# A change to a kernel

A Trainium2 kernel in raw Bass. Each change is traced through the code before it is run; then its result is given, and at the end why.

## The inputs

From the reference program:

~~~python
D_MODEL = 1024
BATCH = 1
SEQ = 256
DEPTH = 2
D_FF = 2816
EPS = 1e-6
NSA_HEADS = 8
NSA_KV_GROUPS = 2
HEAD_DIM = 64
NSA_WIDTH = NSA_HEADS * HEAD_DIM
KV_WIDTH = NSA_KV_GROUPS * HEAD_DIM
CMP_BLOCK = 32
CMP_STRIDE = 16
CMP_HIDDEN = 128
SLC_BLOCK = 64
RATIO = SLC_BLOCK // CMP_STRIDE
SLC_TOP_N = 16
WINDOW = 512
Q_BLOCK = 128
FORCE_BONUS = 1e4
CONV_WIDTH = 512
CONV_K = 3
IN_SIZES = (NSA_WIDTH, 3 * NSA_HEADS, KV_WIDTH, KV_WIDTH, KV_WIDTH, KV_WIDTH,
            KV_WIDTH, KV_WIDTH, CONV_WIDTH, CONV_WIDTH, CONV_WIDTH)
IN_COLS = sum(IN_SIZES)
IN_SPLITS = tuple(int(s) for s in np.cumsum(IN_SIZES)[:-1])
MIX_OUT = NSA_WIDTH + CONV_WIDTH
RWKV_HEAD = 64
RWKV_HEADS = D_MODEL // RWKV_HEAD
DECAY_LORA = 64
AAA_LORA = 64
GATE_LORA = 128
LNX_EPS = 64e-5
DEPTH_2 = 1
MEM_LEN = 256
SSD_HEADS = 16
SSD_HEAD_DIM = 64
SSD_INNER = SSD_HEADS * SSD_HEAD_DIM
SSD_GROUPS = 4
SSD_STATE = 128
SSD_CONV = 4
SSD_CHUNK = 128
ATT_HEADS = 16
ATT_HEAD_DIM = 64
KV_RANK = 256
def setup_inputs(seed=0):
    out = dict(first_inputs(seed))
    for name, value in second_inputs(seed + 1).items():
        if name != "x":
            out[name + "_2"] = value
    for name, value in third_inputs(seed + 2).items():
        if name != "x":
            out[name + "_3"] = value
    return out
def setup_inputs(seed=0):
    import zlib
    import numpy as np
    out = dict(_drawn_inputs(seed))
    spreads = {}
    factors = {'gla_b_gate_3': 3.42, 'gla_norm_3': 35.028, 'kv_norm_3': 23.006, 'swa_sinks_3': 64.0}
    for name, (base, spread) in spreads.items():
        noise = np.random.default_rng([zlib.crc32(name.encode()), seed]).standard_normal(out[name].shape)
        drawn = base * np.exp(spread * noise) if base else spread * noise
        out[name] = __import__('jax').numpy.asarray(drawn.astype(out[name].dtype))
    for name, factor in factors.items():
        out[name] = (out[name] * factor).astype(out[name].dtype)
    return out
~~~

## The kernel

This version passes the check below. Parts that the changes do not touch are left out, as marked.

~~~python
import itertools
from contextlib import ExitStack
import numpy as np
import concourse.bass as bass
from concourse import mybir
P = 128
D = 1024
FF = 2816
NF = FF // P
T1 = 256
T3 = 272
W3 = 320
# ... lines 13 to 33 left out
COLS, NCOL = table(
# ... lines 35 to 84 left out
    cos, sin, turn = np.ones((P, T3), np.float32), np.zeros((P, T3), np.float32), np.zeros((P, P), np.float32)
# ... lines 86 to 97 left out
def bc(ap, *shape):
    full = list(ap.shape) + list(shape)
    for _ in shape:
        ap = ap.unsqueeze(len(ap.shape))
    return ap.broadcast_to(full)
# ... lines 103 to 110 left out
class Line:
    def __init__(self, e, own):
        self.e, self.own, self.n, self.top = e, own, 0, {}
    def wait_ge(self, h, v):
        if self.top.get(id(h), 0) < v:
            self.top[id(h)] = v
            self.e.wait_ge(h, v)
    def mark(self, inst):
        inst.then_inc(self.own, 1)
        self.n += 1
    def turn(self):
        self.wait_ge(self.own, self.n)
    def tt(self, o, a, b, op):
        return self.e.tensor_tensor(o, a, b, op)
    def ts(self, o, a, s1, s2, op0, op1=None):
        if s2 is None:
            return self.e.tensor_scalar(o, a, s1, None, op0)
        return self.e.tensor_scalar(o, a, s1, s2, op0, op1)
    def stt(self, o, a, s, b, op0, op1):
        return self.e.scalar_tensor_tensor(o, a, s, b, op0, op1)
    def cp(self, o, a):
        return self.e.tensor_copy(o, a)
# ... lines 133 to 136 left out
    def act(self, o, a, f, **kw):
        return self.e.activation(o, a, f, **kw)
    def mm(self, o, a, b, first=True, final=True, loose=False):
        return self.e.matmul(o, a, b, start=first, stop=final, skip_group_check=loose)
# ... lines 141 to 146 left out
def p3(ap, k):
    return ap.rearrange("p (k t) -> p k t", k=k)
class Weights:
    def __init__(self, K):
        self.K, self.units = K, []
# ... lines 152 to 158 left out
        self.his, self.before, self.last = [], [], {}
# ... lines 160 to 184 left out
    def hi(self, act, upto):
        for w in range(self.at_act, min(upto, len(self.units))):
            act.wait_ge(self.landed[w % NRAW], 16 * (w // NRAW + 1))
            if self.before[w] is not None:
                act.wait_ge(*self.used(self.before[w]))
            r = w % NRAW * UNIT
            act.act(self.views(w)[0], self.raw[:, r:r + UNIT], ACT.Copy).then_inc(self.cvh, 1)
            self.at_act = w + 1
# ... lines 193 to 195 left out
        hi, lo = self.views(w)
        return e.tt(lo, self.raw[:, r:r + UNIT], hi.bitcast(F32), ALU.subtract)
    def lo(self, dve, upto):
        for w in range(self.at_dve, min(upto, len(self.units))):
            if w % 3 != 2:
                self.low(dve, w).then_inc(self.cvl, 1)
            self.at_dve = w + 1
    def lo_pool(self, pool, upto):
        for w in range(self.at_pool, min(upto, len(self.units))):
            if w % 3 == 2:
                self.low(pool, w).then_inc(self.cvp, 1)
            self.at_pool = w + 1
# ... lines 208 to 214 left out
class K:
# ... lines 216 to 220 left out
        self.W = Weights(self)
        self.par, self.parat = self.place("par", NPAR * SLOT)
        self.cst, self.cols, self.rows = [self.place(n, w)[0] for n, w in
                                          (("cst", NCST), ("cols", NCOL + P), ("rows", NROW))]
        self.xT = p3(self.place("xT", 8 * T3)[0][:, :], 8)
        h, at = self.place("hT_hi", 8 * T3)
        l, lat = self.place("hT_lo", 8 * T3)
        self.Hf, self.Lf = p3(h[:, :], 8), p3(l[:, :], 8)
# ... lines 229 to 233 left out
        self.sq, self.sqR = p3(self.sq_[:, :], 8), {
            T1: self.even("sqr", at, 8, T1), T3: p3(self.alias("sqr3", at, 8 * T3)[:, :], 8)}
        self.rstd = p3(self.place("rstd", 3 * T3)[0][:, :], 3)
# ... lines 237 to 240 left out
        self.banks = ctx.enter_context(nc.psum_tensor("ps", [P, 8, 512], F32))
        self.ps = [self.banks[:, i, :] for i in range(8)]
# ... lines 243 to 280 left out
    def own(self, name, n):
        i, self.nown = self.nown, self.nown + 1
        if i == len(self.owns):
            self.owns.append(name)
        return self.sig(self.owns[i], n)
# ... lines 286 to 298 left out
class Enter:
    def __init__(self, K):
        self.K = K
# ... lines 302 to 304 left out
    def sp(self, sp):
        K, W = self.K, self.K.W
        W.load(sp, 0, 1)
        sp.e.dma_start(K.cols[:, 0:8], K.d["cols"][:, 0:8]).then_inc(self.cg, 16)
        for i in range(4):
            sp.e.dma_start(K.xT[:, 2 * i:2 * i + 2, 0:T1],
                           p3(K.d["x"], 8)[:, 2 * i:2 * i + 2, :]).then_inc(self.xl[i], 16)
        W.load(sp, 1, 4)
        sp.e.dma_start(K.cst[:, 0:NEAR], K.d["cst"][:, 0:NEAR]).then_inc(self.cl, 16)
        sp.e.dma_start(K.cols[:, 8:], K.d["cols"][:, 8:]).then_inc(self.cl, 16)
        W.load(sp, 4)
    def gains(self):
# ... lines 317 to 319 left out
    def all(self, e):
        e.wait_ge(*self.gains())
        e.wait_ge(*self.loaded())
    def tables(self, pool):
        K, late = self.K, self.asked
# ... lines 325 to 328 left out
        pool.e.dma_start(K.rows[:, :], K.d["rows"].broadcast_to([P, NROW])).then_inc(self.c2, 16)
    def have(self, e):
        e.wait_ge(self.c2, 32)
# ... lines 332 to 339 left out
class Store:
    def __init__(self, K, prev):
        self.K, self.prev, self.ol = K, prev, K.sem("out")
    def pe(self, pe):
        pass
    def act(self, act):
        for k in range(8):
            self.prev.upd_act(act, k)
# ... lines 348 to 352 left out
    def sp(self, sp):
        for k in range(8):
            sp.wait_ge(*self.prev.x(k))
            sp.e.dma_start(self.K.out[k], self.K.xT[:, k, 0:T1]).then_inc(self.ol, 16)
        sp.wait_ge(self.ol, 128)
class Norm:
    def __init__(self, K, T, mult, add, bank, sq=None):
        self.K, self.T, self.mult, self.add, self.bank = K, T, mult, add, bank
        self.sq = K.sq if sq is None else sq
        self.sum, self.var, self.rs, self.spr = [K.sig(n, 1) for n in ("nsum", "nvar", "nrs", "nspr")]
# ... lines 363 to 365 left out
    def sums(self, pe, parts, first=True, final=True):
        K, ps = self.K, self.K.ps[self.bank]
        last = len(parts) - 1
        for i, (k, ready) in enumerate(parts):
            pe.wait_ge(*ready)
            for m, c, n in tiles(self.T):
                t = pe.mm(ps[0:n, m:m + 1], self.sq[:, k, c:c + n], K.ones[:, 0:1], first and i == 0 and m == 0,
                          final and i == last, True)
        if final:
            t.then_inc(self.sum.h, 1)
    def variance(self, dve, over=None, then=None):
        ps = self.K.ps[self.bank]
        dve.wait_ge(*self.sum(0))
        for n, a, b in self.parts:
            r, p = self.r[0:n, a:b], ps[0:n, a:b]
            if over is None:
                t = dve.ts(r, p, self.mult, self.add, ALU.mult, ALU.add)
            else:
                dve.turn()
                t = dve.stt(r, p, self.mult, over[0:n, a:b], ALU.mult, ALU.add)
        t.then_inc(self.var.h, 1)
        if then is not None:
            for n, a, b in self.parts:
                dve.mark(dve.ts(then[0][0:n, a:b], ps[0:n, a:b], self.mult * then[1], self.add * then[1], ALU.mult, ALU.add))
    def power(self, pool):
        half = self.K.c("half")
        pool.wait_ge(*self.var(0))
        for n, a, b in self.parts:
            t = pool.tt(self.r[0:n, a:b], self.r[0:n, a:b], half[0:n, :].broadcast_to([n, b - a]), ALU.pow)
        t.then_inc(self.rs.h, 1)
    def spread(self, pe):
        K = self.K
        pe.wait_ge(*self.rs(0))
        for m, c, n in tiles(self.T):
            t = pe.mm(self.out[:, c:c + n], self.r[0:n, m:m + 1].broadcast_to([n, P]), K.ident[0:n, 0:n])
        t.then_inc(self.spr.h, 1)
class RmsExit:
    BANK = 6
    COPIED = (3, 5)
    def __init__(self, K, T, down, gain, j, half, over=None, sq=None):
        self.K, self.T, self.down, self.over = K, T, down, over
        self.sq = K.sq if sq is None else sq
        self.gain = lambda k: K.col(gain, j * 8 + k)
        f = 4.0 if half else 1.0
        self.norm = Norm(K, T, f / D, f * 1e-6, self.BANK, self.sq)
        self.y, self.ya, self.ysq, self.pr, self.xu = [
            K.sig(*a) for a in (("y", 6), ("ycopy", 2), ("ysq", 8), ("pair", 1), ("xu", 8))]
    def pe(self, pe):
        K, more = self.K, self.T == T3
        pe.wait_ge(*self.y(0))
        self.norm.sums(pe, [(0, self.pr(0)), (7, self.ysq(7))])
        K.hold(pe, 3, 6 if more else 4)
        self.norm.spread(pe)
        K.hold(pe, 3, 5)
    def act(self, act):
        K, T = self.K, self.T
        for n in range(8):
            act.wait_ge(*self.down.bank(n))
            act.act(self.sq[:, n, 0:T], self.down.ps(n)[:, 0:T], ACT.Square).then_inc(self.ysq.h, 1)
            if n in self.COPIED:
                act.act(K.yT[:, n, 0:T], self.down.ps(n)[:, 0:T], ACT.Copy).then_inc(self.ya.h, 1)
            if n in (1, 4):
                self.K.W.hi(act, self.down.upto(4 + n // 4))
# ... lines 429 to 431 left out
    def dve(self, dve):
        K, T = self.K, self.T
        for n in range(8):
            if n == 6:
                dve.wait_ge(*self.ysq(6))
                dve.turn()
                self.added(dve, 0, 6).then_inc(self.pr.h, 1)
# ... lines 439 to 445 left out
            if n not in self.COPIED:
                dve.cp(K.yT[:, n, 0:T], self.down.ps(n)[:, 0:T]).then_inc(self.y.h, 1)
# ... lines 448 to 460 left out
        K, T = self.K, self.T
# ... lines 462 to 470 left out
class LayerExit:
    def __init__(self, K, T, down, n, half):
        self.K, self.T, self.down, self.n = K, T, down, n
        self.f = 2.0 if half else 1.0
        self.norm = Norm(K, T, 1.0 / D, self.f * self.f * 1e-5, 6)
        self.y, self.mn, self.yc, self.ysq, self.pr = [
            K.sig(*a) for a in (("y", 8), ("mean", 1), ("yc", 8), ("ysq", 8), ("pair", 3))]
# ... lines 478 to 480 left out
        K, T = self.K, self.T
# ... lines 482 to 488 left out
    def pe(self, pe):
        K = self.K
        self.means(pe)
        K.hold(pe, 3, 7)
        for part, first, final, n in ((0, True, False, 2), (1, False, False, 2), (2, False, False, 1), (3, False, False, 0),
                                      (4, False, True, 4)):
            self.norm.sums(pe, self.squares()[part:part + 1], first, final)
            K.hold(pe, 3, n)
        self.norm.spread(pe)
        K.hold(pe, 3, 6)
    def act(self, act):
        K, T = self.K, self.T
        K.W.hi(act, self.down.upto(5))
        for k in range(8):
            act.wait_ge(*self.yc(k))
            act.act(K.sq[:, k, 0:T], K.yT[:, k, 0:T], ACT.Square).then_inc(self.ysq.h, 1)
    def dve(self, dve):
        K, T = self.K, self.T
# ... lines 507 to 514 left out
        for k in range(8):
            y = K.yT[:, k, 0:T]
            dve.stt(y, self.mean[:, 0:T], -1.0 / D, y, ALU.mult, ALU.add).then_inc(self.yc.h, 1)
            if k in (3, 5, 7):
                i = k - 3
                dve.wait_ge(*self.ysq(i + 1))
                dve.tt(K.sq[:, i, 0:T], K.sq[:, i, 0:T], K.sq[:, i + 1, 0:T], ALU.add).then_inc(self.pr.h, 1)
# ... lines 522 to 528 left out
        K, T = self.K, self.T
# ... lines 530 to 532 left out
    def upd_dve(self, dve, k):
        K, T = self.K, self.T
        dve.wait_ge(*self.norm.spr(0))
        y = K.yT[:, k, 0:T]
        dve.stt(y, y, K.col(f"ln{self.n}_g_2", k), self.norm.out, ALU.mult, ALU.mult).then_inc(self.yn.h, 1)
    def upd_pool(self, pool):
        pass
class Lazy:
    def __init__(self, K, T, prev, gain, j, kept=True, led=False, bank=4):
        self.K, self.T, self.prev, self.led = K, T, prev, led
# ... lines 543 to 545 left out
        self.hh, self.hl, self.sq, self.pr = [K.sig(*a) for a in (("hh", 8), ("hl", 8), ("sq", 8), ("pair", 1))]
        if kept:
            self.rs = K.sig("rstd", 1)
        self.norm = Norm(K, T, 1.0 / D, 1e-6, bank)
        self.start = isinstance(prev, Enter)
        self.var, self.after = K.small[:, 0:3], 4e-6
    def act(self, act):
        K, T = self.K, self.T
        if self.start:
            act.wait_ge(*K.enter.gains())
            for k in range(8):
                self.high(act, k)
            K.W.hi(act, 4)
            K.enter.all(act)
            for k in range(8):
                self.square(act, k)
            return
        self.prev.upd_act(act, 0)
        for k in range(8):
            if k < 7:
                self.prev.upd_act(act, k + 1)
            self.high(act, k)
            self.square(act, k)
    def high(self, act, k):
        act.wait_ge(*self.prev.x(k))
        act.act(self.X[0][:, k, 0:self.T], self.K.xT[:, k, 0:self.T], ACT.Copy, scale=self.gain(k)).then_inc(self.hh.h, 1)
    def square(self, act, k):
        act.act(self.K.sq[:, k, 0:self.T], self.K.xT[:, k, 0:self.T], ACT.Square).then_inc(self.sq.h, 1)
    def dve(self, dve):
        K, T = self.K, self.T
        if self.start:
            dve.wait_ge(*K.enter.gains())
# ... lines 578 to 587 left out
        if not self.led:
            self.variance(dve)
    def low(self, dve, k):
        K, T = self.K, self.T
        dve.stt(self.X[1][:, k, 0:T], K.xT[:, k, 0:T], self.gain(k), self.X[0][:, k, 0:T].bitcast(F32),
                ALU.mult, ALU.subtract).then_inc(self.hl.h, 1)
    def variance(self, dve):
        K, T = self.K, self.T
        for k, j in ((0, 1), (2, 3), (4, 5), (0, 2), (6, 7), (4, 6), (0, 4)):
            if j % 2:
                dve.wait_ge(*self.sq(j))
            else:
                dve.turn()
            t = dve.tt(K.sq[:, k, 0:T], K.sq[:, k, 0:T], K.sq[:, j, 0:T], ALU.add)
# ... lines 602 to 608 stand in the diff
        act.wait_ge(*self.norm.spr(0))
        act.act(self.K.rstd[:, 2, 0:self.norm.T], self.norm.out, ACT.Copy).then_inc(self.rs.h, 1)
    def root(self, pool):
        self.norm.power(pool)
class Again(Lazy):
    def __init__(self, K, T, lead, gain, j):
        self.K, self.T, self.prev, self.lead = K, T, lead, lead
        self.X = K.X[T]
        self.gain = lambda k: K.col(gain, j * 8 + k)
        self.hh, self.hl, self.rs = [K.sig(*a) for a in (("hh", 8), ("hl", 8), ("rstd", 1))]
        self.norm, self.start = lead.entry.norm, False
    def act(self, act):
        for k in range(8):
            act.wait_ge(*self.lead.done(max(k, 1)))
            self.high(act, k)
        self.lead.empty(act)
    def dve(self, dve):
# ... lines 626 to 628 left out
        self.lead.entry.variance(dve)
    def pool(self, pool):
        pass
    def root(self, pool):
        self.lead.turned(pool, self.rs)
class Split:
    AHEAD = 3
    def __init__(self, K, T, prev):
        self.K, self.T, self.prev = K, T, prev
        self.hh, self.hl = K.sig("hh", 8), K.sig("hl", 8)
    def act(self, act):
        K, T = self.K, self.T
        self.prev.upd_act(act, 0)
        for k in range(8):
            if k < 7:
                self.prev.upd_act(act, k + 1)
            act.wait_ge(*self.prev.x(k))
            act.act(K.X[T][0][:, k, 0:T], K.xT[:, k, 0:T], ACT.Copy).then_inc(self.hh.h, 1)
    def dve(self, dve):
        K, T = self.K, self.T
# ... lines 649 to 659 left out
class Full:
    def __init__(self, K, T, prev, gain, j=0, parts=True):
        self.K, self.T, self.prev, self.parts = K, T, prev, parts
        self.gain = lambda k: K.col(gain, j * 8 + k)
        self.sq, self.wh = K.sig("sq", 8), K.sig("whole", 8)
        if parts:
            self.hh, self.hl = K.sig("hh", 8), K.sig("hl", 8)
        self.norm = Norm(K, T, 1.0 / D, 1e-6, 4)
    def pe(self, pe):
        for k in range(8):
            self.norm.sums(pe, [(k, self.sq(k))], k == 0, k == 7)
            self.K.hold(pe, 3, 4 if k == 7 else 2 if self.T == T1 else 1)
        self.norm.spread(pe)
        self.K.hold(pe, 3, 4)
    def act(self, act):
        K, T = self.K, self.T
        for k in range(8):
            self.prev.upd_act(act, k)
            act.wait_ge(*self.prev.x(k))
            act.act(K.sq[:, k, 0:T], K.xT[:, k, 0:T], ACT.Square).then_inc(self.sq.h, 1)
        for k in range(8 * self.parts):
            act.wait_ge(*self.wh(k))
            act.act(K.X[T][0][:, k, 0:T], K.sq[:, k, 0:T], ACT.Copy).then_inc(self.hh.h, 1)
    def dve(self, dve):
        K, T = self.K, self.T
# ... lines 685 to 702 left out
    def __init__(self, K, T, name, src, nk, ready, free=None, spare=()):
        self.K, self.T, self.src, self.nk, self.ready, self.free = K, T, src, nk, ready, free
        self.u = K.W.add(*[K.d[name][j] for j in range(nk)], spare=spare, at=range(nk - len(spare), nk))
        self.after = self.u + nk
# ... lines 707 to 713 left out
    def bank(self, n):
        return self.fin(n) if n < 7 else self.K.W.used(self.u + self.nk - 1)
    def pe(self, pe):
        K, T, nk = self.K, self.T, self.nk
        ends = nk > 8
        groups = [range(3)] * ends + [(k,) for k in range(3 * ends, nk - 3)] + [range(nk - 3, nk)]
        for ks in groups:
# ... lines 721 to 732 left out
    def act(self, act):
        for k in range(self.nk - 3):
            self.K.W.hi(act, min(self.u + k + self.ahead, self.upto(3)))
# ... lines 736 to 741 left out
class Ffn:
    def __init__(self, K, T, wg, wu, wd, entry, exit_):
        self.K, self.T, self.entry = K, T, entry
# ... lines 745 to 757 left out
        K, T = self.K, self.T
# ... lines 759 to 771 left out
        K, T = self.K, self.T
# ... lines 773 to 776 left out
    def pe(self, pe):
        K, T = self.K, self.T
# ... lines 779 to 794 left out
        for j in range(2, NF):
# ... lines 796 to 799 left out
            if j == 2 and self.lazy:
                if lead:
                    pe.wait_ge(*self.entry.rs(0))
# ... lines 803 to 812 left out
        K, T, W, u = self.K, self.T, self.K.W, self.u
# ... lines 814 to 836 left out
    def dve(self, dve):
        K, T, W, u = self.K, self.T, self.K.W, self.u
        self.entry.dve(dve)
        W.lo(dve, u + 8)
        if self.lazy:
            dve.wait_ge(*self.entry.rs(0))
        for j in range(NF):
# ... lines 844 to 846 left out
            if self.lazy:
                dve.tt(tmp, g[:, 0:T], K.rstd[:, 2, 0:T], ALU.mult).then_inc(self.gsc.h, 1)
# ... lines 849 to 862 left out
        K, W, u = self.K, self.K.W, self.u
# ... lines 864 to 879 left out
class Evacs:
    def __init__(self, K, who):
        self.who = who
        self.by = {"A": K.sig("eva", who.count("A")), "D": K.sig("evd", who.count("D"))}
    def __call__(self, i):
        return self.by[self.who[i]](self.who[:i].count(self.who[i]))
    def h(self, i):
        return self.by[self.who[i]].h
class Param:
    def __init__(self, K, slot, *loads):
        self.K, self.slot, self.loads = K, slot, loads
        self.name = f"par{slot}"
        K.count[self.name] = K.count.get(self.name, 0) + 16 * len(loads)
        self.v = K.count[self.name]
    def view(self, i=0):
        off, w, p0, p1, _ = self.loads[i]
        return self.K.par[p0:p1, self.slot * SLOT + off:self.slot * SLOT + off + w]
    def load(self, pool):
        for i, (_, _, _, _, src) in enumerate(self.loads):
            pool.e.dma_start(self.view(i), src).then_inc(self.K.sem(self.name), 16)
    def have(self):
        return self.K.sem(self.name), self.v
class Mixer:
    def lin(self, pe, u, ps, src, T, ready=None):
        W = self.K.W
# ... lines 905 to 911 left out
        W = self.K.W
# ... lines 913 to 921 left out
                if k == 7:
                    t.then_inc(W.done, 1)
class Nsa(Mixer):
# ... lines 925 to 930 stand in the diff
        self.qT = buf(4 * T1, 4, T1)
        self.kD = {s: buf(2 * T1, 2, T1) for s in ("ks", "kw")}
        self.kp = [buf(2 * T1, 2, T1) for _ in range(2)]
        self.V = buf(2 * T1, 2, T1)
        self.gate = buf(2 * 24, 2, 8, 3)
        self.z = buf(4 * 258, 4, 258)
        self.cb = buf(4 * T1, 4, T1)
# ... lines 938 to 941 left out
        self.S = buf(16 * T1, 8, 2, T1)
# ... lines 943 to 945 left out
        self.PC = buf(16 * P, 2, 8, P)
        self.mix = (K.sqR[T1], K.over("nsal", K.start(K.pos[0], PHASE), 8, T1))
# ... lines 948 to 957 stand in the diff
            K.sig(n, 8) for n in ("scores", "rowmax", "exps", "probs", "turned", "pta", "pv", "oh", "ol")]
        self.down = Down(K, T1, "nsa_out", self.mix, 8, lambda k: self.ol(4 + k) if k < 4 else self.chl(k - 4), spare=spare)
        self.exit = exit_(self.down)
        self.next = len(K.W.units)
# ... lines 962 to 981 stand in the diff
            if j in (11, 14):
                self.compressed(pe, (11, 14).index(j))
# ... lines 984 to 1006 left out
        self.exit.pe(pe)
    def hidden(self, pe, s):
# ... lines 1009 to 1014 stand in the diff
            t = pe.mm(self.K.ps[6][:, 0:30], w1[:, j, :], self.E[:, s, j], j == 0, j == 15)
        t.then_inc(self.c1.h, 1)
    def compressed(self, pe, s):
        K = self.K
        w2 = K.cols[:, NCOL:NCOL + P]
# ... lines 1020 to 1026 left out
    def scores(self, pe, w):
        K, m, u = self.K, w // 4, w % 4
# ... lines 1029 to 1035 left out
        for r in range(2):
            o = 64 * r
            q = self.qT[o:o + 64, u, m * P:(m + 1) * P]
# ... lines 1039 to 1042 left out
    def few(self, pe):
        K = self.K
        pe.wait_ge(*self.gs(0))
# ... lines 1046 to 1064 left out
    def turn(self, pe, w):
        K, m, u = self.K, w // 4, w % 4
        pe.wait_ge(*self.pr(w))
        if w:
            pe.wait_ge(*self.pta(w - 1))
        else:
            pe.wait_ge(*self.fc(3))
        K.hold(pe, 5, 2)
        for r in range(2):
            h, b = 2 * u + r, K.ps[5 + r]
            for x in range(2):
                for c in range(m + 1):
                    at = (x * (m + 1) + c) * P
                    t = pe.tr(b[:, at:at + P], self.S[:, h, x, c * P:(c + 1) * P], K.ident)
        t.then_inc(self.tr.h, 1)
    def values(self, pe, w):
        K, m, u = self.K, w // 4, w % 4
# ... lines 1082 to 1085 left out
        for r in range(2):
            h = 2 * u + r
            out = self.out(w)[64 * r:64 * r + 64, :]
            for x in range(2):
                for c in range(m + 1):
                    pe.mm(out, self.V[:, c, x * P + gr * 64:x * P + gr * 64 + 64], self.PT[:, w % 2 * 2 + r, x * (m + 1) + c, :],
                          x == 0 and c == 0, False)
            t = pe.mm(out, self.vc2[0:15, gr, :], self.PC[0:15, m, h, :], False, True)
        t.then_inc(self.pv.h, 1)
    def out(self, w):
        return self.K.ps[(7, 4)[w % 2]][:, 0:P]
# ... lines 1097 to 1119 stand in the diff
                act.wait_ge(*self.c1(s))
                act.act(self.hid[:, s, :, 0:15], ps[6][:, 0:30].rearrange("p (g n) -> p g n", g=2),
                        ACT.Gelu_apprx_tanh).then_inc(self.c1g.h, 1)
# ... lines 1123 to 1168 left out
    def dve(self, dve):
        K, W, ps, ev = self.K, self.K.W, self.K.ps, self.ev
# ... lines 1171 to 1195 stand in the diff
                self.few_max(dve)
            if j == 21:
# ... lines 1198 to 1216 left out
    def blocks(self, dve, s):
        K = self.K
        pe_at = COLS["l0_cmp_pe_" + "kv"[s]][0]
# ... lines 1220 to 1226 left out
        K = self.K
# ... lines 1228 to 1235 left out
    def conv(self, dve, c, p):
        K, z, t = self.K, self.z, self.K.tmp[:, c, 0:T1]
# ... lines 1238 to 1247 left out
        dve.tt(t, t, self.cb[:, c, :], ALU.mult).then_inc(self.cvt.h, 1)
# ... lines 1249 to 1254 left out
    def few_max(self, dve):
        K = self.K
# ... lines 1257 to 1268 left out
        dve.tt(s, s, bc(self.mx3, 15), ALU.subtract).then_inc(self.fx.h, 1)
    def few_probs(self, dve):
# ... lines 1271 to 1278 left out
        dve.wait_ge(*self.gs(0))
        dve.mark(dve.tt(den, den, self.gate[:, :, :, 0], ALU.mult))
        dve.turn()
        dve.tt(s, s, bc(den, 15), ALU.mult).then_inc(self.fp.h, 1)
    def rowmax(self, dve, w):
        K, m, u = self.K, w // 4, w % 4
# ... lines 1285 to 1297 left out
    def probs(self, dve, w):
# ... lines 1299 to 1305 left out
        dve.mark(dve.tt(d22, d22, self.gate[:, m, 2 * u:2 * u + 2, 1:3], ALU.mult))
        dve.turn()
        for r in range(2):
            h = 2 * u + r
            for x in range(2):
                s = self.S[:, h, x, 0:nk]
                t = dve.ts(s, s, den[:, 2 * r + x:2 * r + x + 1], None, ALU.mult)
        t.then_inc(self.pr.h, 1)
    def pool(self, pool):
        W = self.K.W
        pool.wait_ge(*self.K.enter.loaded())
        self.K.enter.tables(pool)
# ... lines 1318 to 1326 stand in the diff
        self.exit.pool(pool)
        W.lo_pool(pool, self.next + 5)
class Rwkv(Mixer):
    C0 = float(np.exp(np.float64(-0.5)))
    EVERY, HOPS, NB, NS = 5, 23, 8, 5
    def __init__(self, K, entry, exit_):
        K.begin()
        self.K, self.entry = K, entry
# ... lines 1335 to 1340 left out
        self.pg = Param(K, 1, (0, 1024, 0, P, d["l1_w_g2"]), row("l1_r_k", 1024))
# ... lines 1342 to 1344 left out
        W = 12288
# ... lines 1346 to 1350 left out
        hf, lf, y, sq, tmp = [flat(v) for v in (K.Hf, K.Lf, K.yT, K.sq, K.tmp)]
# ... lines 1352 to 1367 left out
        self.var = [s[:, 96 + 8 * i:100 + 8 * i] for i in range(2)]
# ... lines 1369 to 1374 left out
        self.kq, self.ks, self.kn, self.kr, self.kd, self.kp = [sg(*a) for a in (
            ("kk", 2), ("kksq", 2), ("kkn", 1), ("kkr", 1), ("keys", 2), ("keysp", 1))]
# ... lines 1377 to 1418 left out
        K, W = self.K, self.K.W
# ... lines 1420 to 1436 left out
    def pe(self, pe):
        K, ps = self.K, self.K.ps
# ... lines 1439 to 1442 left out
        pe.wait_ge(*self.p1.have())
# ... lines 1444 to 1452 left out
        pe.wait_ge(*self.p2.have())
# ... lines 1454 to 1474 left out
    def pe_hop(self, pe, i, s):
        K, ps = self.K, self.K.ps
# ... lines 1477 to 1514 left out
        elif s == 3:
# ... lines 1516 to 1521 left out
            if i == 0:
                pe.wait_ge(*self.pg.have())
            pe.mm(ps[1][:, 0:256], self.lT[:, 2, m * P:(m + 1) * P], self.pg.view(0)[:, cs]).then_inc(self.gt.h, 1)
# ... lines 1525 to 1617 left out
    def act(self, act):
        W = self.K.W
# ... lines 1620 to 1635 left out
        for e in range(8):
            j, m, h = 1 - e // 4, e // 2 % 2, e % 2
            act.wait_ge(*self.l2(e))
            act.act((self.lw, self.a)[j][:, m, h * 512:(h + 1) * 512], self.sbank(e)[:, :],
                    ACT.Sigmoid).then_inc(self.sg.h, 1)
            W.hi(act, self.u + e + 22)
            if e < 2:
                act.wait_ge(*self.kq(e))
                act.act(self.sc[:, e, :], self.kk[:, e, :], ACT.Square).then_inc(self.ks.h, 1)
# ... lines 1645 to 1662 left out
    def act_hop(self, act, i, s):
        K, ps, C0 = self.K, self.K.ps, self.C0
        ln, sl = i % 2, i % self.NS
        if s == 0:
# ... lines 1667 to 1673 left out
            act.act(self.pc[sl], ps[1][:, 256:260].rearrange("p (u c) -> p u c", u=2), ACT.Exp,
                    scale=-C0).then_inc(self.xe.h, 1)
# ... lines 1676 to 1680 left out
        elif s == 3:
            act.wait_ge(*self.gt(i))
            act.act(self.reg(self.lw, i), ps[1][:, 0:256], ACT.Copy).then_inc(self.ge.h, 1)
        elif s in (14, 17):
# ... lines 1685 to 1692 left out
        elif s in (15, 18):
# ... lines 1694 to 1696 left out
            act.act(self.compact(self.kk, i)[q], self.Sb(i, 0)[q, 256:512].rearrange("p (x j) -> p x j", x=4), ACT.Copy,
                    scale=-1.0).then_inc(self.ue.h, 1)
# ... lines 1699 to 1706 left out
    def dve(self, dve):
        K, W, T = self.K, self.K.W, T1
# ... lines 1709 to 1714 left out
        dve.ts(xx[:, :, 0:1], h[:, :, 0:1], -1.0, None, ALU.mult).then_inc(self.one.h, 1)
# ... lines 1716 to 1745 left out
        K, q = self.K, n % 8
# ... lines 1747 to 1751 left out
        K, q = self.K, n % 8
        hi, lo = self.xm[n // 8]
# ... lines 1754 to 1757 left out
    def evac_dve(self, dve, n, dst):
        for m in range(2):
            dve.wait_ge(*self.projected(n, 2 * m))
            dve.cp(dst[:, m, 0:512], self.K.ps[4 * (n > 0) + 2 * m][:, :]).then_inc(self.ed.h, 1)
    def keys(self, dve):
        W = self.K.W
# ... lines 1764 to 1796 left out
    def dve_hop(self, dve, i, s):
        K, ps = self.K, self.K.ps
# ... lines 1799 to 1846 left out
        elif s in (16, 19):
# ... lines 1848 to 1863 left out
        elif s == 20:
            var = self.var[ln]
# ... lines 1866 to 1890 left out
        W = self.K.W
# ... lines 1892 to 1911 left out
    def pool_hop(self, pool, i, s):
        K = self.K
# ... lines 1914 to 1941 left out
        elif s == 20:
# ... lines 1943 to 1950 left out
            var = self.var[ln]
# ... lines 1952 to 1961 left out
class Hybrid(Mixer):
    def __init__(self, K, entry, exit_):
        K.begin()
        K.hybrid = self
        self.K, self.entry = K, entry
        d, sg = K.d, K.own
        self.pt = Param(K, 0, (0, 256, 0, P, d["tokw"]), (256, 512, 0, P, d["kidx"]))
        cols = [("xbc", 16), ("z_2", 8), ("g_ssd", 8), ("ckv", 2), ("qidx", 8)]
# ... lines 1970 to 2034 left out
    def bank(self, j):
        return self.K.ps[j % 4 if j < 16 else j % 2]
    def gbank(self, x):
        return self.K.ps[6 if x == 1 else 7]
    def pe(self, pe):
        K, W, ps, ev = self.K, self.K.W, self.K.ps, self.ev
        self.first(pe, self.u, ps[0:4], K.X[T1], T1, self.entry.hh, self.entry.hl)
        tw, kw = [p3(self.pt.view(i), 8) for i in range(2)]
# ... lines 2043 to 2255 left out
    def turn(self, pe, w):
        K, m, u = self.K, w // 8, w % 8
        if w == 0:
            K.hold(pe, 4, 8)
        pe.wait_ge(*self.pr(w))
        if w > 1:
            pe.wait_ge(*self.pta(w - 2))
        else:
            pe.wait_ge(*self.uve(w))
        K.hold(pe, 4 + w % 2, 2 * (w > 5))
        for r in range(2):
            for c in range(m + 1):
                at = (r * (m + 1) + c) * P
                t = pe.tr(K.ps[4 + w % 2][:, at:at + P], self.S[:, w % 4, r, c * P:(c + 1) * P], K.ident)
        t.then_inc(self.tr.h, 1)
# ... lines 2271 to 2412 left out
    def gate(self, act, x):
# ... lines 2414 to 2646 left out
    def rowmax(self, dve, w):
# ... lines 2648 to 2650 left out
        S = self.S[:, w % 4, :, 0:nk]
# ... lines 2652 to 2725 left out
    def bank(self, j):
        return self.K.ps[2 + j % 4 if j < 8 else j % 2]
# ... lines 2728 to 2775 left out
    def turn(self, pe, w):
        pe.wait_ge(*self.pr(w))
        if w > 1:
            pe.wait_ge(*self.pta(w - 2))
        for c in range(2):
            t = pe.tr(self.K.ps[w % 2][:, c * P:(c + 1) * P], self.S[:, w, c * P:(c + 1) * P], self.K.ident)
        t.then_inc(self.tr.h, 1)
# ... lines 2783 to 2907 left out
    def pe(self, pe):
        pass
    def act(self, act):
        pass
# ... lines 2912 to 2931 left out
class Gla(Mixer):
# ... lines 2933 to 2971 left out
    def pe(self, pe):
# ... lines 2973 to 2975 left out
        wl, wg = p3(self.pl.view(0), 8), self.pl.view(1)
# ... lines 2977 to 3141 left out
    def scaled(self, act, h):
        act.wait_ge(*self.orr(h))
        for m in range(2):
            t = act.act(self.oS[h % 2][:, m, :], self.obank(h)[:, m * 256:m * 256 + 256], ACT.Copy,
                        scale=self.r[h][:, m:m + 1])
# ... lines 3147 to 3265 left out
    def variance(self, dve, h):
        dve.wait_ge(*self.om(h))
        if h > 1:
            dve.wait_ge(*self.ot(h - 2))
        dve.cp(self.oS[h % 2][0:16, 2, :], self.K.ps[3][0:16, 0:256]).then_inc(self.ob.h, 1)
        dve.wait_ge(*self.oq(h))
        for n, a, b in ((P, 0, 2), (16, 2, 3)):
            r = self.r[h][0:n, a:b]
            t = dve.stt(r, r, 1.0 / 256, self.entry.var[0:n, a:b], ALU.mult, ALU.add)
        t.then_inc(self.ov.h, 1)
    def last(self, dve, h):
        o = self.oS[h % 2][0:16, 2, :]
        dve.wait_ge(*self.orr(h))
        dve.ts(o, o, self.r[h][0:16, 2:3], None, ALU.mult).then_inc(self.osd.h, 1)
# ... lines 3280 to 3293 left out
    def pool(self, pool):
# ... lines 3295 to 3300 left out
        gains = K.cols[:, self.gains:self.gains + 8]
        pool.wait_ge(*self.pl.have())
        pool.tt(wl, wl, bc(gains, 16), ALU.mult).then_inc(self.wf.h, 1)
# ... lines 3304 to 3312 left out
    def root(self, pool, h):
        r, half = self.r[h], self.K.c("half")
        pool.wait_ge(*self.ov(h))
        for n, a, b in ((P, 0, 2), (16, 2, 3)):
            t = pool.tt(r[0:n, a:b], r[0:n, a:b], half[0:n, :].broadcast_to([n, b - a]), ALU.pow)
        t.then_inc(self.orr.h, 1)
# ... lines 3319 to 3322 left out
    def pe(self, pe, j, src, bank):
        pe.wait_ge(*self.qs(j))
        pe.mm(bank[:, 0:self.T], self.K.c("turn"), src).then_inc(self.rm.h, 1)
# ... lines 3326 to 3333 left out
class Shared(Mixer):
# ... lines 3335 to 3350 left out
    def pe(self, pe):
        K, W, T = self.K, self.K.W, T3
        for k in range(8):
            pe.wait_ge(*self.entry.hl(k))
            for i in range(4):
                W.need(pe, self.u + i)
                t = pe.mm3(K.ps[2 + i][:, 0:T], W.col(self.u + i, k), [x[:, k, 0:T] for x in K.X["kv"]], k == 0, k == 7)
                if k == 7:
                    t.then_inc(W.done, 1)
            if k < 7:
                t.then_inc(self.kd.h, 1)
# ... lines 3362 to 3382 left out
    def act(self, act):
        self.entry.act(act)
# ... lines 3385 to 3388 left out
    def kept(self, act):
        K, r = self.K, self.entry.norm.r
        act.wait_ge(*self.entry.norm.rs(0))
        act.wait_ge(*self.tv(0))
        act.act(self.V[0:16, 2, :], K.ps[5][0:16, 0:256], ACT.Copy, scale=r[0:16, 2:3]).then_inc(self.v0.h, 1)
# ... lines 3394 to 3396 left out
        act.act(self.V[32:48, 2, :], self.V[0:16, 2, :], ACT.Copy).then_inc(self.va.h, 1)
    def dve(self, dve):
        self.entry.dve(dve)
    def keys(self, dve, rs):
        K, ps = self.K, self.K.ps
        K.enter.have(dve)
        dve.wait_ge(*rs(0))
        dve.tt(self.sin, K.c("sin"), K.rstd[:, 2, 0:T3], ALU.mult).then_inc(self.ts.h, 1)
        dve.wait_ge(*self.ts(0))
# ... lines 3406 to 3421 left out
    def turned(self, pool, rs):
        pool.wait_ge(*rs(0))
        pool.tt(self.cos, self.K.c("cos"), self.K.rstd[:, 2, 0:T3], ALU.mult).then_inc(self.tc.h, 1)
# ... lines 3425 to 3435 left out
class Swa(Mixer):
# ... lines 3437 to 3513 left out
    def turn(self, pe, w):
        b = self.K.ps[4]
        pe.wait_ge(*self.pr(w))
        if w:
            pe.wait_ge(*self.pta(w - 1))
        else:
            pe.wait_ge(*self.tb(0))
        self.K.hold(pe, 4, 2 if w > 8 else 1)
        for r in range(2):
            pe.tr(b[:, r * P:(r + 1) * P], self.row(w)[:, 176 * r:176 * r + P], self.K.ident)
        t = pe.tr(b[0:48, 256:384], self.row(w)[:, P:176], self.K.ident)
        t.then_inc(self.tr.h, 1)
# ... lines 3526 to 3572 left out
    def query(self, act, j, bank):
# ... lines 3574 to 3576 left out
        act.act(self.qs[:, j % 4, :], bank[:, 0:T1], ACT.Copy, scale=0.125).then_inc(self.rope.qs.h, 1)
# ... lines 3578 to 3617 left out
    def rotated(self, dve, j):
        t1, t2 = self.t1[:, j % 4, :], self.t2[:, j % 2, :]
        self.rope.dve(dve, j, t2, self.product(j), self.sin)
        dve.tt(self.qT[:, j, :], t1, t2, ALU.add).then_inc(self.rq.h, 1)
# ... lines 3622 to 3628 left out
    def rowmax(self, dve, w):
        K, m = self.K, w % 2
        mx, _ = self.st[w]
        S = self.row(w)
# ... lines 3633 to 3643 left out
    def probs(self, dve, w):
# ... lines 3645 to 3649 left out
        dve.tt(s, s, bc(den, 144), ALU.mult).then_inc(self.pr.h, 1)
    def pool(self, pool):
# ... lines 3652 to 3657 left out
        rows = self.S[:, 0:16 * 304].rearrange("p (u m c) -> p m u c", m=2, c=304)
# ... lines 3659 to 3678 left out
        W.lo_pool(pool, self.next + 5)
def build(K, stages):
# ... lines 3681 to 3685 left out
    def rms(gain, j, half, scaled, sq=None):
        return lambda down: RmsExit(K, K.T, down, gain, j, half, K.small[:, 0:3] if scaled else None, sq)
    def layer(n, half):
        return lambda down: LayerExit(K, K.T, down, n, half)
    def ffn1(prev, n):
        return Ffn(K, T1, n + "_w_gate", n + "_w_up", n + "_w_down", Lazy(K, T1, prev, n + "_pre_g", 0),
                   rms(n + "_post_g", 0, True, True))
    def ffn2(prev, n, ln):
        return Ffn(K, T1, n + "_w_gate_2", n + "_w_up_2", n + "_w_out_2", Split(K, T1, prev), layer(ln, True))
    def ffn3(prev, a, b):
        entry = Again if isinstance(prev, Shared) else Lazy
        T = K.T = T1 if a else T3
        return Ffn(K, T, f"g3_{a}{b}", f"u3_{a}{b}", f"d3_{a}{b}", entry(K, T, prev, "norm_gains_3", a * 6 + 4 * b),
# ... lines 3699 to 3705 stand in the diff
        lambda p: ffn1(p, "l1_ffn2"),
        lambda p: ffn2(p, "ffn1", 1),
# ... lines 3708 to 3712 left out
        lambda p: Gla(K, Lazy(K, T3, p, "norm_gains_3", 2, bank=6), rms("norm_gains_3", 3, False, False, K.Hf)),
        lambda p: ffn3(p, 0, 1),
        lambda p: Shared(K, Lazy(K, T3, p, "kv_norm_3", 0, False, True, 6)),
        lambda p: ffn3(p, 1, 0),
        lambda p: Swa(K, Lazy(K, T1, p, "norm_gains_3", 8, False), rms("norm_gains_3", 9, False, False, K.Hf)),
# ... lines 3718 to 3722 left out
def program(nc, arrays, stages):
    d = {n: nc.dram_tensor("in_" + n, a.shape, F32, kind="ExternalInput").ap() for n, a in arrays.items()}
    out = nc.dram_tensor("out_0", (D // P, P, T1), F32, kind="ExternalOutput").ap()
# ... lines 3726 to 3778 left out
def layout(v):
    d = {"x": tiled(v["x"][0]), "cst": constants(), "meta_tokens_3": tiled(v["meta_tokens_3"])}
    cols = np.zeros((P, NCOL + P), np.float32)
# ... lines 3782 to 3855 left out
~~~

## The check

Each version is built for the chip and then run in the instruction-level simulator with its race detector on. The run must end, and the outputs must be finite and agree with the reference within bounds. A version can fail by a data race, a semaphore race, a deadlock, NaN or inf, wrong values, a read of memory that it has not written, or a refusal by the build. The simulator fills memory that was never written with NaN and refuses most reads of bytes that still belong to an earlier tile.

## Change 1, to the kernel above

~~~diff
--- before.py
+++ after.py
@@ -602,7 +602,7 @@
             if (k, j) != (0, 4):
                 dve.mark(t)
         t.then_inc(self.pr.h, 1)
-        self.norm.variance(dve, then=(self.var, self.after))
+        self.norm.variance(dve, then=self.after and (self.var, self.after))
     def pool(self, pool):
         self.prev.upd_pool(pool)
     def scale(self, act):
@@ -925,6 +925,7 @@
     def __init__(self, K, entry, exit_):
         K.begin()
         self.K, self.entry = K, entry
+        entry.after = None
         d = K.d
         self.u = K.W.add(*[d["nsa_in"][j] for j in range(20)], *[d["nsa_v"][j] for j in range(2)])
         buf = K.carve(0)
@@ -948,10 +949,12 @@
         buf(2048 + ROW // 4)
         self.pg = Param(K, 0, (0, 192, 0, P, d["nsa_g"]))
         self.pw = [Param(K, 1, (0, SLOT, 0, P, d["cmp_w1_k"])), Param(K, 0, (0, SLOT, 0, P, d["cmp_w1_v"]))]
-        self.ev = Evacs(K, "AAAADDAAAAAADDDDDDDDDD")
+        self.ev = Evacs(K, "D" * 22)
         self.fs, self.fx, self.fe, self.fp, self.ft = [K.own(n, 1) for n in ("few", "fewmax", "fewexp", "fewpr", "fewtr")]
         self.fc = K.own("fewkept", 4)
-        self.gt, self.gs = K.own("gate", 1), K.own("gsig", 1)
+        self.gt, self.gs, self.wf = K.own("gate", 1), K.own("gsig", 1), K.own("gainfold", 1)
+        self.gains = COLS["l0_mix_pre_g"][0]
+        self.r1, self.r2 = K.rstd[:, 2, 0:T1], K.rstd[:, 0, 0:T1]
         self.cE, self.c1, self.c1g, self.c2, self.ckv = [K.own(n, 2) for n in ("cE", "c1", "c1g", "c2", "ckv")]
         self.cvt, self.chh, self.chl = [K.own(n, 4) for n in ("cvt", "chh", "chl")]
         self.sc, self.mx, self.ex, self.pr, self.tr, self.pta, self.pv, self.oh, self.ol = [
@@ -962,20 +965,22 @@
         self.st = [(K.small[:, 64 * u:64 * u + 4], K.small[:, 64 * u + 16:64 * u + 20]) for u in range(4)]
         self.mx3, self.den3 = [K.small[:, at:at + 16].rearrange("p (m h) -> p m h", m=2) for at in (320, 336)]
     def bank(self, j):
-        return self.K.ps[j % 4]
+        return self.K.ps[j + 1 if j in (4, 5) else j % 4]
     def pe(self, pe):
         K, W, ps, ev = self.K, self.K.W, self.K.ps, self.ev
         src = K.X[T1]
-        self.entry.pe(pe)
         self.first(pe, self.u, ps[0:4], src, T1, self.entry.hh, self.entry.hl)
+        self.entry.norm.sums(pe, [(0, self.entry.pr(0))])
         wg = p3(self.pg.view(), 8)
-        pe.wait_ge(*self.pg.have())
+        pe.wait_ge(*self.wf(0))
         for m in range(2):
             for k in range(8):
-                t = pe.mm(ps[4][:, m * 24:m * 24 + 24], K.sq[:, k, m * P:(m + 1) * P], wg[:, k, :], k == 0, k == 7)
+                t = pe.mm(ps[4][:, m * 24:m * 24 + 24], K.xT[:, k, m * P:(m + 1) * P], wg[:, k, :], k == 0, k == 7)
         t.then_inc(self.gt.h, 1)
+        self.entry.norm.spread(pe)
         for j in range(4, 20):
-            pe.wait_ge(*ev(j - 4))
+            if j > 5:
+                pe.wait_ge(*ev(j - 8 if j in (8, 9) else j - 4))
             self.lin(pe, self.u + j, self.bank(j), src, T1)
             if j in (9, 12):
                 self.hidden(pe, (9, 12).index(j))
@@ -1009,6 +1014,7 @@
         w1 = self.pw[s].view().rearrange("p (j n) -> p j n", j=16)
         pe.wait_ge(*self.pw[s].have())
         pe.wait_ge(*self.cE(s))
+        pe.wait_ge(*self.ev(5))
         if s:
             pe.wait_ge(*self.c1g(0))
         for j in range(16):
@@ -1097,23 +1103,15 @@
     def act(self, act):
         K, W, ps, ev = self.K, self.K.W, self.K.ps, self.ev
         self.entry.act(act)
-        for j in range(22):
+        W.hi(act, self.u + 7)
+        self.entry.scale(act)
+        act.wait_ge(*self.gt(0))
+        for m in range(2):
+            t = act.act(self.gate[:, m].rearrange("p b c -> p (b c)"), ps[4][:, m * 24:m * 24 + 24], ACT.Sigmoid,
+                        scale=self.entry.norm.r[:, m:m + 1])
+        t.then_inc(self.gs.h, 1)
+        for j in range(4, 22):
             act.wait_ge(*W.used(self.u + j))
-            p = self.bank(j)
-            if j < 4:
-                act.act(self.qT[:, j, :], p[:, 0:T1], ACT.Copy, scale=0.125).then_inc(ev.h(j), 1)
-            elif j in (6, 7):
-                for i in range(2):
-                    rows, k = p[64 * i:64 * i + 64, 0:T1], self.kD[("ks", "kw")[j - 6]]
-                    act.act(k[0:64, i, :], rows, ACT.Copy)
-                    t = act.act(k[64:128, i, :], rows, ACT.Copy)
-                t.then_inc(ev.h(j), 1)
-            elif 8 <= j < 12:
-                act.act(self.cb[:, j - 8, :], p[:, 0:T1], ACT.Copy).then_inc(ev.h(j), 1)
-            if j == 1:
-                act.wait_ge(*self.gt(0))
-                act.act(self.gate.rearrange("p a b c -> p (a b c)"), ps[4][:, 0:48],
-                        ACT.Sigmoid).then_inc(self.gs.h, 1)
             W.hi(act, self.u + j + 6)
             if j in (10, 13):
                 s = (10, 13).index(j)
@@ -1171,25 +1169,40 @@
         self.entry.dve(dve)
         K.enter.have(dve)
         dve.mark(dve.e.memset(self.z[:, :, 0:2], 0.0))
-        dve.wait_ge(*self.gt(0))
+        W.lo(dve, self.u + 6)
+        dve.wait_ge(*self.entry.rs(0))
+        dve.mark(dve.tt(self.r2, self.r1, self.r1, ALU.mult))
         for j in range(22):
             dve.wait_ge(*W.used(self.u + j))
             p = self.bank(j)
-            if j in (4, 5):
+            if j < 4:
+                dve.stt(self.qT[:, j, :], p[:, 0:T1], 0.125, self.r1, ALU.mult, ALU.mult).then_inc(ev.h(j), 1)
+            elif j in (4, 5):
                 k = self.kp[j - 4]
                 for i in range(2):
-                    rows = p[64 * i:64 * i + 64, :]
-                    dve.cp(k[0:64, i, 0:T1], rows[:, 0:T1])
-                    t = dve.cp(k[64:128, i, 0:T1 - 1], rows[:, 1:T1])
+                    rows, r = p[64 * i:64 * i + 64, :], self.r1[64 * i:64 * i + 64, :]
+                    dve.tt(k[0:64, i, 0:T1], rows[:, 0:T1], r, ALU.mult)
+                    t = dve.tt(k[64:128, i, 0:T1 - 1], rows[:, 1:T1], r[:, 1:T1], ALU.mult)
                 t.then_inc(ev.h(j), 1)
                 self.blocks(dve, j - 4)
+            elif j in (6, 7):
+                k = self.kD[("ks", "kw")[j - 6]]
+                for i in range(2):
+                    rows, r = p[64 * i:64 * i + 64, 0:T1], self.r1[64 * i:64 * i + 64, :]
+                    dve.tt(k[0:64, i, :], rows, r, ALU.mult)
+                    t = dve.tt(k[64:128, i, :], rows, r, ALU.mult)
+                t.then_inc(ev.h(j), 1)
+            elif 8 <= j < 12:
+                dve.tt(self.cb[:, j - 8, :], p[:, 0:T1], self.r1, ALU.mult).then_inc(ev.h(j), 1)
             elif 12 <= j < 16:
-                dve.cp(self.z[:, j - 12, 2:258], p[:, 0:T1]).then_inc(ev.h(j), 1)
+                dve.turn()
+                dve.tt(self.z[:, j - 12, 2:258], p[:, 0:T1], self.r2, ALU.mult).then_inc(ev.h(j), 1)
             elif 16 <= j < 20:
                 self.conv(dve, j - 16, p)
             elif j == 21:
                 for m in range(2):
-                    dve.cp(self.V[:, m, :], ps[m][:, 0:256]).then_inc(ev.h(20 + m), 1)
+                    dve.ts(self.V[:, m, :], ps[m][:, 0:256], self.entry.norm.r[:, m:m + 1], None,
+                           ALU.mult).then_inc(ev.h(20 + m), 1)
             if j > 16:
                 self.conv_lo(dve, j - 17)
             if j == 19:
@@ -1318,9 +1331,14 @@
         self.pg.load(pool)
         self.pw[0].load(pool)
         self.entry.pool(pool)
-        for j in range(22):
+        wg = p3(self.pg.view(), 8)
+        pool.wait_ge(*self.pg.have())
+        pool.tt(wg, wg, bc(self.K.cols[:, self.gains:self.gains + 8], 24), ALU.mult).then_inc(self.wf.h, 1)
+        W.lo_pool(pool, self.u + 6)
+        self.entry.root(pool)
+        for j in range(4, 22):
             W.lo_pool(pool, self.u + j + 6)
-            if j == 2:
+            if j == 4:
                 pool.wait_ge(*self.gt(0))
                 self.pw[1].load(pool)
         self.down.pool(pool)
@@ -3699,7 +3717,7 @@
                    rms("norm_gains_3", a * 6 + 4 * b + 1, True, True))
     plan = [
         lambda p: ffn1(p, "l0_ffn1"),
-        lambda p: Nsa(K, Full(K, T1, p, "l0_mix_pre_g"), rms("l0_mix_post_g", 0, False, False, K.Hf)),
+        lambda p: Nsa(K, Lazy(K, T1, p, "l0_mix_pre_g", 0, bank=6), rms("l0_mix_post_g", 0, False, False, K.Hf)),
         lambda p: ffn1(p, "l0_ffn2"),
         lambda p: ffn1(p, "l1_ffn1"),
         lambda p: Rwkv(K, Full(K, T1, p, "l1_mix_pre_g", parts=False), rms("l1_mix_post_g", 0, False, False)),
~~~

### Trace

1. The diff, hunk by hunk.
   - `Lazy.variance`: `then` becomes None when `self.after` is None.
   - `Nsa.__init__`: `entry.after = None`; all 22 evacuations are now on DVE; new `wf`, `gains`, `r1 = K.rstd[:, 2]`, `r2 = K.rstd[:, 0]`.
   - `bank(j)`: j=4 goes to ps[5], j=5 to ps[6], the rest to j%4.
   - PE: sums after `first`, gate from `K.xT`, then spread; new `ev` indices.
   - `hidden`: adds a wait on `ev(5)` for ps[6].
   - ACT: `W.hi(u+7)`, `scale`, gate sigmoid per m; evacuations removed.
   - DVE: `W.lo(u+6)`, wait on `rs`, r2, scaled evacuations.
   - Pool: folds gains into wg, `lo_pool(u+6)`, `root`, loop from 4.
   - Plan: `Full` (bank 4) becomes `Lazy` with bank=6.

2. Algebra. X now holds x·gain, without the row rstd.
   - q: `0.125 * p * r1`. ks/kw: p·r1. kp: rows·r, and the shifted half uses `rows[:, 1:T1]` with `r[:, 1:T1]`, both 255 wide.
   - V has tokens on partitions and takes `norm.r[:, m:m+1]`; the gate does likewise, as an ACT scale.
   - Convolution: cb gets r1. z gets r2 = r1², and p of j=16..19 stays unscaled, so the product z·p carries r² if `conv` multiplies them. Its inner lines are left out, but its call receives raw `p` and its last line multiplies by cb. The factors fit.
   - The gate uses raw xT, so its gain must come from wg; `pool.tt(wg, wg, bc(cols, 24))` has shape [P,8,24] on both sides, in SBUF, legal for GPSIMD.

3. Start-up order. PE `first` needs hh, hl and units u..u+3. ACT gives hh and sq in `entry.act`; DVE gives hl and then `pr`. The previous phase prepares units past its end: the same pattern as `self.next + 5` in the pool lines. PE sums wait on `pr(0)` and raise `norm.sum`; DVE variance raises var; Pool does wg, `lo_pool`, then power, raising `norm.rs`; PE waits `wf` for the gate, then `norm.rs` in spread, and raises spr; ACT `scale` waits spr and raises `entry.rs`; DVE waits `entry.rs`. Could this cycle? `W.hi(act, u+7)` precedes `scale`, and may wait for the predecessor of u+6 to be used. If that is u, PE finishes it in `first`, which needs only hh, hl and earlier conversions. Pool's `lo_pool(u+6)` needs hi conversions issued before `scale`. No cycle shows.

4. Later weight conversion. At j=6 PE needs u+6: its hi is in `W.hi(u+7)`; its lo comes in a loop on Pool (`u+j+6` = u+10), or on DVE by its hidden loop lines. PE completes u+4 without any `ev` wait, since j=4 and 5 skip it. Closed for Pool and ACT; the DVE loop line is left out and unchanged.

5. Banks and `ev`. j=6 writes ps[2], waits ev(2); j=7 writes ps[3], ev(3); j=8 writes ps[0], ev(0); j=9 writes ps[1], ev(1). j=10 writes ps[2] and waits ev(6), its last occupant; j=12 waits ev(8) for ps[0]; j=19 waits ev(15) for ps[3]. All evacuations are on DVE, one counter of 22. `"D" * 22` gives index j for each, and 20+m for V. The count closes.

6. ps[5] at j=4 and ps[6] at j=5. ps[6] holds the norm sums in columns 0 and 1. DVE reads them before var; PE passes spread only after `norm.rs`, which follows var. With `after` None no second DVE read remains. Does ACT's `scale` still read `norm.out` when j=5 writes ps[6]? No wait between spread and j=5 covers it: `W.hi(u+7)` and both lo calls precede that read. The answer turns on which bank holds `norm.out`, and lines 363-365 are left out.

7. Printed evidence on that bank. In the passing `Norm.variance`, the `then` loop reads `ps[0:n, a:b]` after `var` was raised, while `spread` needs only var then rs and writes `self.out`. Nothing orders those two. The Trainium skill's PSUM page says that accesses by two engines to one bank and quadrant collide even on disjoint columns. Since that version passes a check that counts bank conflicts, `out` is most likely in another bank than the sums. `Full` with bank 4 is followed by `hold(pe, 3, 4)` right after spread, so bank 3 is an unlikely home; the neighbour above fits, which gives ps[7] for bank 6. The choice of 5 and 6 for j=4, 5, leaving 7 alone, agrees. This is inference, not a printed line.

8. Later users of ps[7] and ps[4]. PE needs hi of u+7 at j=7. ACT converts it only after `used(u+4)`, behind `scale` and the gate sigmoids, in a strict FIFO. The last ACT conversion is raised on completion of a later ACT instruction, so uses from `hidden` (j=9) or `compressed` (j=11) on come after both reads. `hidden` writes ps[6] and has `ev(5)`. ps[5] was freed by ev(4), implied by that wait.

9. Parameter slot 0. Pool loads pg, waits `pg.have()`, writes wg, raises wf; PE waits wf. `pw[1]` overwrites slot 0 after `gt(0)`, raised by the last gate matmul. Pool's own in-place write finished before that matmul. No stale or overwritten read.

10. xT and sq. PE reads xT after all eight `hh`, each behind `prev.x(k)`; the exit rewrites xT much later. sq is summed by DVE in place and read by PE in sums; the mix halves written over it come after `used(u+j)` waits with j of 16 and above. Removing DVE's early `gt(0)` wait is covered by those and by `rs(0)`, since spread follows the gate in PE order.

11. r2 and norm.r. `r2` is marked, and z evacuations call `dve.turn()` first, so that same-engine read is guarded. The r1 read is behind `rs(0)`. `norm.r` is read by ACT for the gate and by DVE at j=21. Would r2 in `K.rstd[:, 0]` overwrite it? Its placement is left out. `st[0]` covers `K.small[:, 0:4]`, which explains dropping `then`: no reader is left, as this exit is built with scaled False.

12. DVE operands. `dve.tt` has one PSUM input and one SBUF input at the same start partition, so at most one PSUM tensor and one SBUF tensor. Outputs at 0 or 64 with 64 lanes match the old copies. cb is now DVE-written and DVE-read in `conv`; the old ACT-to-DVE wait must have gone through `ev(8+c)`, and that name now counts DVE completions, so it still guards.

13. Weighing. No certain fault appears. The riskiest access is the j=5 write to ps[6] against `scale`'s read of `norm.out`; it closes only by step 7, from the unordered `then` reads in the passing code. Second is where `norm.r` sits against r2. The rework is consistent in algebra, counters and bank reuse, so a pass is forecast, with a data race as the main alternative.

Verdict before the run: it passes the check (chance of passing: 73 in 100).

### Result

The version passed the check. It also gave the right result on a Trainium2 chip.

## Why change 1 passed

A near version failed with a data race:

~~~text
PsumBankConflict: PSUM bank conflict (core 0): PE WRITE(ps) and the earlier DVE READ(ps) both use PSUM bank 6, partitions 0-31, and nothing orders them: the earlier instruction is DVE instruction #177 and engine PE is only synchronized with DVE instructions through #176.
Prior Instruction I-7579 : DVE TensorScalarPtr out=[dt.float32@small_71_set:[[464, 128], [1, 2]]] in=[dt.float32@ps_set+3072:[[4096, 128], [1, 2]], 0.00000000390625, 0.000000000004] op0=AluOpType.mult reverse0=False op1=AluOpType.add reverse1=False apply_transpose=False is_tensor_scalar_addr=False is_scalar_tensor_tensor=False is_tensor_tensor_scan=False negate_second_output=False  update:S[s_own_dve]++1
[cut]
~~~

From that version to this one:

~~~diff
--- before.py
+++ after.py
@@ -603,5 +603,5 @@
                 dve.mark(t)
         t.then_inc(self.pr.h, 1)
-        self.norm.variance(dve, then=(self.var, self.after))
+        self.norm.variance(dve, then=self.after and (self.var, self.after))
     def pool(self, pool):
         self.prev.upd_pool(pool)
@@ -926,4 +926,5 @@
         K.begin()
         self.K, self.entry = K, entry
+        entry.after = None
         d = K.d
         self.u = K.W.add(*[d["nsa_in"][j] for j in range(20)], *[d["nsa_v"][j] for j in range(2)])
~~~

The tight place is PSUM bank 6. The entry now sums its squares there (`bank=6`), and `bank(j)` puts j=5 there too. At j=4 and j=5 PE skips the `ev` wait, so the only later order against DVE that the printed lines show comes through `spread`: it waits `norm.rs`, which Pool raises after `var`. That covers the variance read that raises `var`, and nothing DVE does after it.

The near version kept `then=(self.var, self.after)`. Its second read follows `var`, goes to `small` and is only marked on DVE's own semaphore. The message names it: input at `ps_set+3072`, and 3072/512 is bank 6; the factor 0.00000000390625 is 4e-6/1024; the update is `s_own_dve`. PE is synchronized only through #176, likely the read that raised `var`, while this read is #177. The PE write is cut from the message; it is likely the j=5 product, since `hidden`, the other printed write to `ps[6]` near it, comes later and behind `ev(5)`; the bank that `spread` writes is not printed.

Here `entry.after = None` makes `then` None, so #177's read is never issued and the `var` chain covers every DVE read of the sums. Nothing needs the copy: this exit is built with scaled False, so `over` is None. The deciding rule, that two engines on one bank and quadrant must be ordered, is in the message and in the Trainium skill's PSUM page.

The trace in hindsight. The forecast was right. Step 6 decided it: "With `after` None no second DVE read remains". Step 11 is false in its cause: `st[0]` covering `K.small[:, 0:4]` "explains dropping `then`"; the message shows an unordered read of bank 6 by DVE #177. Step 13 ranked `scale`'s read of `norm.out` first; the near version failed at the sums' second read. Step 7 guessed the bank of `norm.out`, whose lines are left out; the pass agrees with a bank other than 6, but does not name it. Steps 2, 3, 4, 10, 11 and 12 also rest partly on left-out lines: `conv`, the weight predecessors, DVE's loop conversion, the reuse of `sq`, the place of `norm.r`, the old guard of `cb`. The pass settles these for this version.

To carry over. When a norm's sums move to a PSUM bank that a later matmul reuses without an evacuation wait, list every read of the sums and check that none follows the increment on which the matmul's order rests.
